# A change to a kernel

A Trainium2 kernel in raw Bass. Each change is traced through the code before it is run; then its result is given, and at the end why.

## The inputs

From the reference program:

~~~python
D_MODEL = 1024
BATCH = 1
SEQ = 1024
DEPTH = 1
D_MIX = 2 * D_MODEL
D_POOL = D_MIX // 2
D_MLSTM = D_MIX - D_POOL
POOL_WINDOWS = (2, 4, 8, 16)
N_POOL_GROUPS = len(POOL_WINDOWS)
POOL_GROUP_DIM = D_POOL // N_POOL_GROUPS
N_HEADS = 4
HEAD_DIM = D_MLSTM // N_HEADS
QKV_BLOCK = 4
N_QKV_BLOCKS = D_MLSTM // QKV_BLOCK
CONV_WIDTH = 5
CHUNK = 128
N_DIRS = 2
EPS = 1e-6
NEG_INF = -1e30
D_MIX_2 = D_MODEL
HEAD_DIM_2 = 64
W_A = D_MIX_2 // 4
W_B = D_MIX_2 // 4
W_C = D_MIX_2 - W_A - W_B
N_HEADS_A = W_A // HEAD_DIM_2
N_Q_HEADS = W_C // HEAD_DIM_2
GQA_GROUP = 4
N_KV_HEADS = N_Q_HEADS // GQA_GROUP
KV_W = N_KV_HEADS * HEAD_DIM_2
CONV_WIDTH_2 = 31
CONV_PAD = CONV_WIDTH_2 // 2
WINDOW = 128
BLOCK = 128
N_BUCKETS = 32
MAX_DISTANCE = 128
LN_EPS = 1e-5
NEG_INF_2 = -1e30
DEEPNORM_ALPHA = (2 * DEPTH) ** 0.25
DEEPNORM_BETA = (8 * DEPTH) ** -0.25
SPLITS = (W_A, W_A, W_A,
          W_B, W_B, W_B,
          W_C, KV_W, KV_W, W_C)
_drawn_inputs = setup_inputs
def setup_inputs(seed=0):
    out = dict(first_inputs(seed))
    for name, value in second_inputs(seed + 1).items():
        if name != "x":
            out[name + "_2"] = value
    return out
def setup_inputs(seed=0):
    import zlib
    import numpy as np
    out = dict(_drawn_inputs(seed))
    spreads = {}
    factors = {'conv_b': 3.953,
     'ln_in_b_2': 2.77,
     'gmlp_ln_g_2': 8.0,
     'gmlp_ln_b_2': 53.043,
     'b_spatial_2': 6.273,
     'conv_b_2': 8.0,
     'conv_ln_g_2': 8.0,
     'conv_ln_b_2': 39.963,
     'attn_sink_2': 64.0,
     'rel_bias_2': 5.475,
     'post_ln_b_2': 2.737}
    for name, (base, spread) in spreads.items():
        noise = np.random.default_rng([zlib.crc32(name.encode()), seed]).standard_normal(out[name].shape)
        drawn = base * np.exp(spread * noise) if base else spread * noise
        out[name] = __import__('jax').numpy.asarray(drawn.astype(out[name].dtype))
    for name, factor in factors.items():
        out[name] = (out[name] * factor).astype(out[name].dtype)
    return out
~~~

## The kernel

This version passes the check below. Parts that the changes do not touch are left out, as marked.

~~~python
from contextlib import ExitStack
import numpy as np
import concourse.bass as bass
from concourse import mybir
F32 = mybir.dt.float32
F32R = mybir.dt.float32r
ALU = mybir.AluOpType
ACT = mybir.ActivationFunctionType
AX_X = mybir.AxisListType.X
P = 128
S = 1024
D = 1024
NT = S // P
KT = D // P
HALF = 512
CW = 256
# ... lines 17 to 22 left out
NH = 4
HD = 256
TAPS = 5
NU = NH * NT * 2
ROWS = 2 * NH * NT
AUG = HD + 1
# ... lines 29 to 33 left out
RELS = 512
BAND = 3 * P
V_G, V_PS, V_CB, V_MH, V_SK, V_CW = 0, 8, 16, 24, 32, 40
# ... lines 37 to 40 left out
V_LG = V_GB + 2
V_LB = V_LG + 2
V_N = V_LB + 2
# ... lines 44 to 47 left out
def shape_constants():
# ... lines 49 to 61 left out
    hot = np.zeros((33, RELS), np.float32)
# ... lines 63 to 82 left out
def build(nc, I, out):
# ... lines 84 to 86 left out
    for _, _, layout in plan:
        first.append(first[-1] + size[layout])
    NCH = len(plan)
    W_POOL, W_OP, W_MX, W_MZ, W_OM, W_2 = 0, 8, 12, 16, 20, 24
# ... lines 91 to 113 left out
    nm_t = nc.dram_tensor("nmax", [ROWS, P], F32)
# ... lines 115 to 117 left out
    with ctx:
        def sb(name, shape, dt=F32):
            return ctx.enter_context(nc.sbuf_tensor(name, shape, dt))
        def region(kb4, *groups):
            found = []
            for group in groups:
                with ExitStack() as tmp:
                    found += [tmp.enter_context(nc.sbuf_tensor(n, s, t)) for n, s, t in group]
            sb(f"pad_{groups[0][0][0]}", [P, kb4])
            return found
        def sem(name):
            return ctx.enter_context(nc.semaphore(name))
        wraw = sb("wraw", [P, KT, CW])
# ... lines 131 to 144 stand in the diff
            [("glu", [P, 2, GPAD], F32), ("_h", [P, 6 * S - 2 * GPAD - 4], F32), ("agb", [P, 2, S], F32)],
        )
        xr, yp_hi, um, ym_hi, x2_hi, res = region(
# ... lines 148 to 157 left out
        def y2(j, part):
            if j < 4:
                return y2a[:, (j + 2) % 4, part, :]
            return (y2b, y2c)[j // 2 - 2][:, j % 2, part, :]
        (_k, vrow, vrow2, junk, relst, hot,
# ... lines 163 to 169 stand in the diff
         _a, wsr, wsT, sg, bb, bsb,
         pog, pob) = region(
            8976,
            [("_k", [P, 4 * XPAD], F32), ("vrow", [V_CW2, P], F32), ("vrow2", [V_N - V_CW2, P], F32), ("junk", [P, D], F32),
             ("relst", [8, RELS], F32), ("hot", [33, RELS], F32)],
            [("px", [P, 2, XPAD], F32), ("pta", [P, XPAD], F32), ("ptb", [P, XPAD], F32),
             ("sz", [P, 2, S], F32), ("yr", [P, 2, HALF], F32), ("pw", [P, 2, 2, CW], F32)],
            [("hst", [P, 2, NT, CW], F32)],
            [("cva", [P, 2, S], F32), ("mzs", [P, 2, HALF], F32), ("bd", [P, KT, P], F32),
# ... lines 179 to 185 stand in the diff
             ("rpc", [ROWS, 4], F32), ("rms8", [36, 4, NT], F32), ("rn", [ROWS, ROWS], F32)],
            [("hm", [P, 2, NT, CW], F32), ("gob", [P, D], F32), ("lgb", [P, D], F32), ("lbb", [P, D], F32),
             ("sqj", [P, HALF], F32)],
            [("kA", [P, S], F32), ("kB", [P, S], F32), ("vt", [P, NT, P], F32), ("qT2", [P, 2, S], F32),
             ("rbias", [P, 4, BAND], F32), ("sp", [P, 2, 2, SPW], F32), ("pT", [P, 2, BAND], F32)],
            [("_a", [P, 5 * S], F32), ("wsr", [P, 4, P], F32), ("wsT", [P, 4, P], F32), ("sg", [P, 2, HALF], F32),
             ("bb", [P, 2, P], F32), ("bsb", [P, 2, P], F32)],
            [("pog", [P, D], F32), ("pob", [P, D], F32)],
# ... lines 194 to 199 stand in the diff
        relw = sb("relw", [33, 8])
        VT = sb("VT", [P, V_N])
        wn = sb("wn", [P, 3, KT, 4])
        gbias = sb("gbias", [P, 2, 8])
        ones = sb("ones", [P, P])
# ... lines 205 to 207 left out
        rs = sb("rs", [P, NT])
        bn = sb("bn", [P, NT, 2, 6])
        mv = sb("mv", [P, NT, 2])
        den = sb("den", [P, 2, 2])
        sink = sb("sink", [P, 8])
        nsink = sb("nsink", [P, 8])
# ... lines 214 to 219 stand in the diff
        wide = [ctx.enter_context(nc.psum_tensor(f"wide{m}", [P, S], F32)) for m in range(2)]
# ... lines 221 to 233 stand in the diff
            "a_p a_pT a_cg a_y2hi a_vt a_out "
            "g_init g_bd g_bdh g_br g_P g_kw g_ymul g_ymlo g_gob g_xh g_out g_part g_nm g_sk"
        ).split()
# ... lines 237 to 239 left out
        def unit(n):
            h, p, d = n // 16, n % 16 // 2, n % 2
            ck = p if d == 0 else NT - 1 - p
            return h, p, d, ck, d * 32 + h * 8 + ck
# ... lines 244 to 250 stand in the diff
            return (2 * (n // 4) + n % 2, n % 4 // 2) if n >= 12 else (n // 2, n % 2)
        def yt_last(i):
            return hc0[:, 2 * i:2 * i + 2, :].rearrange("p a b -> p (a b)")
        def smz_last(i):
            return qT0[:, i // 2, (i % 2) * HALF:(i % 2 + 1) * HALF]
# ... lines 256 to 265 left out
        def y_tile(n):
# ... lines 267 to 269 left out
            g, hf, p, _ = piece(n - 8)
            return gated[g][:, p, hf * HALF:(hf + 1) * HALF], 4 + 2 * g + p, hf
        @block.sync
        def _(sp_):
# ... lines 274 to 289 left out
            rows = [("norm_in_g", 0), ("pool_scale", 0), ("conv_b", 0), ("mh_norm_w", 0), ("skip_w", 0)]
# ... lines 291 to 347 left out
            for n in range(16):
# ... lines 349 to 354 left out
                if n == 9:
                    sp_.wait_ge(s["v_r"], 1)
                    for d in range(2):
                        for a in range(2):
                            sp_.dma_start(rms8[32 * d:32 * d + 4, a, :],
                                          rp[32 * d:32 * d + 32, a:a + 1]
                                          ).then_inc(s["l_am"], 16)
                if n == 11:
# ... lines 363 to 372 stand in the diff
                if n == 0:
                    sp_.wait_ge(s["t_gate"], 1)
                    sp_.wait_ge(s["a_c"], KT)
                elif n <= 12:
                    sp_.wait_ge(s["g_ymul"], n)
                if n == 12:
                    sp_.wait_ge(s["t_inter"], 3 * 14)
                dst = smzb[:, :] if n < 12 else smz_last(n - 12)
                j, nh = head_quarter(n)
# ... lines 382 to 387 stand in the diff
            sp_.wait_ge(s["g_ymlo"], 16)
            sp_.dma_start(hm[:, 0, :, :], hpool_d[:, :, 2 * CW:3 * CW]).then_inc(s["l_h2"], 16)
            sp_.dma_start(gob[:, :], I["norm_out_g"].partition_broadcast(P)).then_inc(s["l_ln"], 16)
            sp_.dma_start(lgb[:, :], I["ln_in_g_2"].partition_broadcast(P)).then_inc(s["l_ln"], 16)
            sp_.dma_start(lbb[:, :], I["ln_in_b_2"].partition_broadcast(P)).then_inc(s["l_ln"], 16)
            wt(W_OM + 3)
            sp_.wait_ge(s["v_h2"], 2 * NT)
# ... lines 395 to 397 left out
            for t in range(NT):
                sp_.wait_ge(s["v_xh"], t + 1)
                if t < LATE:
                    sp_.wait_ge(s["g_xh"], t + 1)
                sp_.dma_start(res_d[:, t, :], h2[:, t, :]).then_inc(s["o_sp0" if t < 3 else "o_sp1"], 16)
            wt(W_AV)
            sp_.wait_ge(s["a_ss2"], 2 * NT)
            sp_.dma_start(wsr[:, :, :], I["w_spatial_2"][0].rearrange("h i j -> i h j")).then_inc(s["l_rows2"], 16)
            for h in range(4):
                sp_.dma_start(bsb[64 * (h % 2):64 * (h % 2) + 64, h // 2, :],
                              I["b_spatial_2"][0, h].partition_broadcast(64)).then_inc(s["l_rows2"], 16)
# ... lines 409 to 452 left out
        def _(g_):
            def split(w):
                g_.wait_ge(s["l_wraw"], 16 * (w + 1))
                if w != W_2:
                    if w >= 2:
                        g_.wait_ge(s["t_gemm"], done(w - 2))
                    g_.tensor_copy(whi[w % 2][:, :, :], wraw[:, :, :]).then_inc(s["w_hi"], 1)
                g_.wait_ge(s["w_hi"], w + 1)
                g_.tensor_tensor(wlo[w % 2][:, :, :], wraw[:, :, :], whi[w % 2][:, :, :].bitcast(F32),
                                 ALU.subtract).then_inc(s["w_lo"], 1)
# ... lines 463 to 477 left out
            for n in range(3):
                if n:
                    g_.wait_ge(s["t_bt"], 2 * n)
# ... lines 481 to 483 left out
            def heads_blocks(h):
                if h:
                    g_.wait_ge(s["t_hw"], 12 * h)
                else:
                    g_.wait_ge(s["o_mz0"], 128)
                    g_.wait_ge(s["o_mz1"], 128)
                for m in range(2):
                    expand(bdh[:, m, :], 2, 2 * h + m).then_inc(s["g_bdh"], 1)
            def weighted_keys(n):
                _, p, d, ck, r = unit(n)
                h = n // 16
                if p < NT - 1:
                    m = upd_of(h, p, d)
                    if m >= 2:
                        g_.wait_ge(s["t_upd"], m - 1)
# ... lines 499 to 553 stand in the diff
                g_.wait_ge(s["l_ln"], 48)
                g_.wait_ge(s["a_ss2"], NT * half + t + 1)
                sl = slice(half * HALF, (half + 1) * HALF)
                g_.tensor_tensor(h2[:, t, sl], h2[:, t, sl], gob[:, sl], ALU.mult).then_inc(s["g_gob"], 1)
            def offset(t, scaled, row, name):
                g_.wait_ge(s[scaled], t + 1)
                g_.tensor_tensor(h2[:, t, :], h2[:, t, :], row[:, :], ALU.add).then_inc(s[name], 1)
# ... lines 561 to 572 left out
            g_.wait_ge(s["o_sp0"], 48)
            g_.memset(glu[:, :, 0:PAD2], 0.0).then_inc(s["g_init"], 1)
            g_.memset(glu[:, :, PAD2 + S:GPAD], 0.0).then_inc(s["g_init"], 1)
# ... lines 576 to 580 left out
            def split_part(w, part):
# ... lines 582 to 588 left out
                ins = g_.tensor_tensor(wlo[w % 2][:, ks, :], wraw[:, ks, :], whi[w % 2][:, ks, :].bitcast(F32),
# ... lines 590 to 592 left out
            def sinks(x):
                g, _, p, _, _ = pair(x)
                g_.tensor_copy(sp[:, x % 2, :, BAND], nsink[:, 4 * g + 2 * p:4 * g + 2 * p + 2]
                               ).then_inc(s["g_sk"], 1)
            def scale_p(x):
                g, _, _, _, nb = pair(x)
# ... lines 599 to 625 left out
        def _(pe):
            last = {}
            def take(b, name, value):
                if b in last:
                    pe.wait_ge(s[last[b][0]], last[b][1])
                last[b] = (name, value)
                bank_of[name, value] = b
                return bank[b]
# ... lines 634 to 647 left out
            def group(w, i, hi, lo, name, value, between=None, ks=range(KT), ps=None):
                _, _, layout = plan[w]
# ... lines 650 to 681 left out
            pe.transpose(ps[:, V_CW2:V_N], vrow2[:, :], cst[0:V_N - V_CW2, C_ID:C_ID + V_N - V_CW2]
                         ).then_inc(s["t_vec"], 1)
            ring[1] = 1
            def turn_x(hf):
                for j in range(KT):
# ... lines 687 to 691 left out
                    mm.then_inc(s["t_x"], 1)
# ... lines 693 to 698 left out
            for g in range(4):
                for i in range(0 if g else 2, 4):
                    group(2 * g, i, u_hi, u_lo, "a_px", 4 * g + i + 1)
# ... lines 702 to 708 stand in the diff
                pe.wait_ge(s[f"l_pw{g % 2}"], 16 * (g // 2 + 1))
                for i in range(4):
# ... lines 711 to 716 left out
                    mm.then_inc(s["t_mix"], 1)
# ... lines 718 to 791 left out
            def headwise(h, i):
# ... lines 793 to 810 left out
                mm.then_inc(s["t_hw"], 1)
            def scores(h, b):
# ... lines 813 to 819 left out
                mm.then_inc(s["t_st"], 1)
            def turn_h(h, i):
                n = 4 * h + i
                mt, nh = head_quarter(n)[0] % 2, head_quarter(n)[1]
                pe.wait_ge(s["v_hn"], NT * (h + 1) if h < NH - 1 else NT * h + 4 * nh + 4)
# ... lines 825 to 832 left out
            def units(h):
                q, v = qTs[h % 2], vs[h % 2]
# ... lines 835 to 848 stand in the diff
                        ps = take((0, 4)[n % 2], "a_tmp", i + 1)
                        for k in range(2):
                            mm = pe.matmul(ps[:, 0:AUG], q[:, k, ck * P:(ck + 1) * P], Cst[:, d, k, :],
                                           start=(k == 0), stop=(k == 1))
                        mm.then_inc(s["t_inter"], 1)
# ... lines 854 to 860 left out
                    if h and n % 16 in TURN:
                        turn_h(h - 1, TURN[n % 16])
                    if h + 1 < NH:
                        for i in FILL.get(n % 16, ()) if n % 16 else ():
# ... lines 865 to 870 stand in the diff
                scores(0, b)
            pe.wait_ge(s["a_r"], 6)
            pe.wait_ge(s["v_r"], 4)
            ps = take(6, "v_cols", 1)
# ... lines 875 to 881 stand in the diff
            pe.wait_ge(s["g_ymlo"], 12)
            early = [group(W_OM, i, ym_hi, ym_lo, "v_h2", i + 1, ks=range(0, 6)) for i in range(4)]
            for i in range(2):
                turn_h(NH - 1, i)
# ... lines 886 to 889 left out
            pe.wait_ge(s["g_ymlo"], 14)
            def turn_x2(n):
                hf, j = n // 8, n % 8
                pe.wait_ge(s["v_xh"], 4 * hf + 4)
# ... lines 894 to 898 left out
            for i, (c, t) in enumerate(out_order()):
                if i == 4:
                    pe.wait_ge(s["g_ymlo"], 16)
# ... lines 902 to 980 left out
            def turn_p(x):
                _, _, _, _, nb = pair(x)
# ... lines 983 to 989 left out
            def weigh(x):
                g, _, _, lo, nb = pair(x)
# ... lines 992 to 1053 left out
        def filled(eng, t_name, t_value, name, value):
            eng.wait_ge(s[t_name], t_value)
            return bank[bank_of[name, value]]
        @block.vector
        def _(ve):
# ... lines 1059 to 1152 left out
            for j in range(KT):
# ... lines 1154 to 1160 left out
                for q in (0, 1, 3, 4):
                    sh = q - mid
                    a0, a1 = max(0, -sh), S - max(0, sh)
                    ins = ve.scalar_tensor_tensor(acc[:, a0:a1], um[:, j, a0 + sh:a1 + sh], tap(q), acc[:, a0:a1],
# ... lines 1165 to 1185 left out
            def rows_stage():
# ... lines 1187 to 1207 left out
                ve.wait_ge(s["l_am"], 64)
                for d, step in ((0, 1), (1, -1)):
                    r = slice(32 * d, 32 * d + 4)
                    chain(ve.tensor_tensor_scan(rms8[r, 2, ::step], rms8[r, 0, ::step], rms8[r, 1, ::step], 0.0,
# ... lines 1212 to 1218 stand in the diff
                ve.tensor_tensor(rb[:, :], nM[:, :], rb[:, :], ALU.subtract).then_inc(s["v_r"], 1)
            def decays():
# ... lines 1221 to 1224 left out
            def chunk_stats(h, n):
                ck = unit(n)[3]
                ve.wait_ge(s["v_h"], n + 1)
                ve.bn_stats(bn[:, ck, 0, :], hcs[h % 2][:, ck, :]).then_inc(s["v_bnv"], 1)
                stats[0] += 1
            def chunk_mean(n):
                ck = unit(n)[3]
                ve.wait_ge(s["v_bnv"], stats[0])
                ve.bn_aggr(mv[:, ck, :], bn[:, ck, 0, :]).then_inc(s["v_bnv"], 1)
                stats[0] += 1
# ... lines 1235 to 1240 stand in the diff
                                 ALU.subtract, ALU.mult).then_inc(s["v_hn"], 1)
            def mix_y(h, i):
                n = 4 * h + i
                j = V_MH + head_quarter(n)[0]
                if h == NH - 1:
# ... lines 1246 to 1248 left out
                    ve.scalar_tensor_tensor(y, ps[:, :], VT[:, j:j + 1], y, ALU.mult, ALU.add).then_inc(s["v_y1"], 1)
                    ve.wait_ge(s["v_y1"], 12 + 2 * i + 1)
                    ve.wait_ge(s["l_smz"], 16 * 16)
                    ve.tensor_tensor(y, y, smz_last(i), ALU.mult).then_inc(s["v_y1"], 1)
# ... lines 1253 to 1286 stand in the diff
                        sums = both[:, :, HD]
                        ve.wait_ge(s["v_tot"], n + 1)
# ... lines 1289 to 1293 left out
                        mark(ve.tensor_tensor(den[:, 0, :], den[:, 0, :], cols[:, 1, r0:r + 1:r - r0], ALU.max))
                        if p >= 5:
                            chunk_stats(h, n - 3)
# ... lines 1297 to 1302 stand in the diff
                            if p < NT // 2:
                                if m_ == 1 and e == 0 and h >= 2:
                                    ve.wait_ge(s["t_h"], 4 * (h - 1))
                                ins = ve.tensor_scalar(acc, both[:, e, 0:HD], den[:, 1, e:e + 1], None, ALU.mult)
                            else:
                                ve.wait_ge(s["v_h"], n - 1)
# ... lines 1309 to 1319 stand in the diff
                        for i in FILL.get(m_, ()):
                            if i >= 8:
# ... lines 1322 to 1326 left out
                ve.wait_ge(s["v_bnv"], stats[0])
                ve.tensor_scalar(v1_[:, :], mv[:, :, 1], EPS, None, ALU.add).then_inc(s["v_lnv"], 1)
            rows_stage()
            ve.wait_ge(s["o_mz0"], 128)
            ve.wait_ge(s["o_mz1"], 128)
# ... lines 1332 to 1338 stand in the diff
            for h in range(NH):
                units(h)
            roots(NH - 1)
# ... lines 1342 to 1347 left out
            def tile_norm(t, eps, value, gain, bias, done_name, late):
# ... lines 1349 to 1351 left out
                ve.tensor_scalar(v1_[:, t:t + 1], mv[:, t, 1:2], eps, None, ALU.add).then_inc(s["v_lnv"], 1)
# ... lines 1353 to 1356 left out
                if t < late:
                    ins = ve.tensor_scalar(h2[:, t, :], h2[:, t, :], rs[:, t:t + 1], None, ALU.mult)
                else:
                    ins = ve.scalar_tensor_tensor(h2[:, t, :], h2[:, t, :], rs[:, t:t + 1], bias[:, :],
# ... lines 1361 to 1370 left out
                tile_norm(t, v2_[:, t:t + 1], NT + NH + t + 1, lgb, lbb, "v_xh", LATE)
# ... lines 1372 to 1403 left out
            def conv2(q0, q1):
                for q in range(q0, q1):
                    for m in range(2):
                        src, acc = glu[:, m, q:q + S], wide[m][:, :]
                        w = VT[:, V_CW2 + 2 * q + m:V_CW2 + 2 * q + m + 1]
                        if q == 0:
                            ins = ve.tensor_scalar(acc, src, w, VT[:, V_CB2 + m:V_CB2 + m + 1], ALU.mult, ALU.add)
                        else:
                            ve.wait_ge(s["v_cv2"], 2 * q + m - 1)
                            dst = cacc[:, m, :] if q == TAPS2 - 1 else acc
                            ins = ve.scalar_tensor_tensor(dst, src, w, acc, ALU.mult, ALU.add)
# ... lines 1415 to 1419 left out
                ve.tensor_scalar(v1_[:, :], mv[:, :, 1], LN_EPS, None, ALU.add).then_inc(s["v_lnv"], 1)
# ... lines 1421 to 1464 left out
                    ve.tensor_tensor(src, src, sg[:, (n - 1) % 2, :], ALU.mult).then_inc(s["v_yab"], 1)
# ... lines 1466 to 1477 left out
            def pair_scores(x):
                g, n, p, _, nb = pair(x)
# ... lines 1480 to 1493 left out
            def gate_out(x):
                g, n, p, _, _ = pair(x)
# ... lines 1496 to 1547 left out
            def final_norm(t):
# ... lines 1549 to 1552 left out
                ve.tensor_scalar(v1_[:, t:t + 1], mv[:, t, 1:2], LN_EPS, None, ALU.add).then_inc(s["v_lnv"], 1)
# ... lines 1554 to 1557 left out
                ins = ve.reciprocal(rs[:, t:t + 1], sd[:, t:t + 1])
# ... lines 1559 to 1576 left out
        def _(ac):
# ... lines 1578 to 1587 left out
            def high_u(n):
                hf, j = n // 8, n % 8
                ps = filled(ac, "t_x", n + 1, "v_ulo", n + 1)
                ac.activation(u_hi[:, j, hf * HALF:(hf + 1) * HALF], ps[:, :], ACT.Copy,
                              scale=VT[:, V_G + j:V_G + j + 1]).then_inc(s["a_uhi"], 1)
# ... lines 1593 to 1603 left out
            ac.activation(whi[0][:, :, :], wraw[:, :, :], ACT.Copy).then_inc(s["w_hi"], 1)
# ... lines 1605 to 1614 left out
            for g in range(4):
                if g:
                    ac.wait_ge(s["t_mix"], 4 * g)
# ... lines 1618 to 1624 stand in the diff
                    ac.wait_ge(s["v_yr"], 4 * g)
                for i in range(4):
                    m, nh = i // 2, i % 2
                    ps = filled(ac, "t_gemm", first[2 * g + 1] + i + 1, "a_sz", 4 * g + i + 1)
# ... lines 1629 to 1655 left out
            for n in range(16):
# ... lines 1657 to 1676 left out
                if n == 9:
                    ac.wait_ge(s["v_rif"], 2)
                    ac.activation(rl[:, :], rl[:, :], ACT.Exp, scale=-1.0).then_inc(s["a_r"], 1)
                    ac.wait_ge(s["a_r"], 1)
                    ac.activation(rl[:, :], rl[:, :], ACT.Ln, bias=1.0).then_inc(s["a_r"], 1)
            def evac_features(h, i):
                if i == 0 and h >= 2:
                    ac.wait_ge(s["t_inter"], 14 * (h - 1))
                    ac.wait_ge(s["g_kw"], 14 * (h - 1))
# ... lines 1686 to 1695 left out
            def evac_scores(h, b):
                if h >= 2:
                    ac.wait_ge(s["g_P"], 16 * (h - 1))
                ps = filled(ac, "t_st", 2 * h + b + 1, "a_st", 2 * h + b + 1)
                ac.activation(STs[h % 2][:, 4 * b:4 * b + 4, :], ps[:, :].rearrange("p (c t) -> p c t", c=4), ACT.Copy
# ... lines 1701 to 1723 stand in the diff
                              scale=VT[:, V_SK + j:V_SK + j + 1]).then_inc(s["a_t1"], 1)
# ... lines 1725 to 1736 stand in the diff
                    _, p, d, _, r = unit(n)
# ... lines 1738 to 1745 stand in the diff
                        if n >= 4:
                            ac.wait_ge(s["v_h"], n - 3)
                        ac.activation(tmps[p % 2][:, d, :], ps[:, 0:AUG], ACT.Copy, scale=cols[:, 0, r:r + 1]
                                      ).then_inc(s["a_tmp"], 1)
                    if h == NH - 1 and m == 15:
                        for k in range(12, 16):
                            skip_part(k)
# ... lines 1753 to 1760 stand in the diff
                        for i in FILL.get(m, ()):
                            if i < 8:
# ... lines 1763 to 1771 stand in the diff
            ac.activation(r4[:, 0, :], nM[:, :], ACT.Exp, bias=rpc[:, 0:1]).then_inc(s["a_r"], 1)
# ... lines 1773 to 1778 stand in the diff
            for h in range(NH):
                units(h)
            ac.wait_ge(s["v_lnv"], NH)
# ... lines 1782 to 1784 left out
            def square_h(t, half=1):
                ac.wait_ge(s["v_h2"], 1 + out_order().index((2 * half + 1, t)))
# ... lines 1787 to 1790 left out
            def root_h(t):
                ac.wait_ge(s["v_lnv"], NH + t + 1)
# ... lines 1793 to 1888 left out
            for n in range(4):
                m, hf = n // 2, n % 2
                ps = filled(ac, "t_cv", 4 + n + 1, "a_cs", n + 1)
                ac.activation(gated[2][:, m, hf * HALF:(hf + 1) * HALF], ps[:, :], ACT.Silu,
                              scale=VT[:, V_LG + m:V_LG + m + 1], bias=VT[:, V_LB + m:V_LB + m + 1]
# ... lines 1894 to 1959 left out
~~~

## The check

Each version is built for the chip and then run in the instruction-level simulator with its race detector on. The run must end, and the outputs must be finite and agree with the reference within bounds. A version can fail by a data race, a semaphore race, a deadlock, NaN or inf, wrong values, a read of memory that it has not written, or a refusal by the build. The simulator fills memory that was never written with NaN and refuses most reads of bytes that still belong to an earlier tile.

## Change 1, to the kernel above

~~~diff
--- before.py
+++ after.py
@@ -131,14 +131,14 @@
         whi = [sb(f"whi{i}", [P, KT, CW], F32R) for i in range(2)]
         wlo = [sb(f"wlo{i}", [P, KT, CW], F32R) for i in range(2)]
         SL = KT * S
-        (u_hi, u_lo, qT0, qT1, kt0, kt1, v0, v1, ST0, ST1, Wb, brd, tmpj, smzb, h2, Q, y2a, _q, y2b, glu, _h, agb) = region(
+        (u_hi, u_lo, qT0, qT1, kt0, kt1, v0, v1, ST0, ST1, Wb, yt1, tmpj, smzb, h2, Q, y2a, _q, y2b, glu, _h, agb) = region(
             2 * SL,
             [("u_hi", [P, KT, S], F32R), ("u_lo", [P, KT, S], F32R)],
             [("qT0", [P, 2, S], F32), ("qT1", [P, 2, S], F32),
              ("kt0", [P, NT, HD], F32), ("kt1", [P, NT, HD], F32),
              ("v0", [P, NT, AUG], F32), ("v1", [P, NT, AUG], F32),
              ("ST0", [P, NT, P], F32), ("ST1", [P, NT, P], F32), ("Wb", [P, 2, P], F32),
-             ("brd", [P, 2, 2, P], F32), ("tmpj", [P, 2, AUG], F32),
+             ("yt1", [P, HALF], F32), ("tmpj", [P, 2, AUG], F32),
              ("smzb", [P, HALF], F32)],
             [("h2", [P, NT, D], F32), ("Q", [P, 4, NT * CW], F32)],
             [("y2a", [P, 4, 2, S], F32R), ("_q", [P, 2, NT * CW], F32), ("y2b", [P, 2, 2, S], F32R)],
@@ -163,7 +163,7 @@
          px, pta, ptb, sz, yr, pw,
          hst,
          cva, mzs, bd, bt, wg, ga,
-         hc0, Pm, kwb, bdh, Amat, hc1, Cst, tmpi, yt, gs, nM, cols,
+         hc0, Pm, kwb, bdh, Amat, hc1, Cst, tmpi, yt0, gs, nM, cols,
          rif, rl, rb, r4, rz, rp, rpc, rms8, rn,
          hm, gob, lgb, lbb, sqj,
          kA, kB, vt, qT2, rbias, sp, pT,
@@ -179,7 +179,7 @@
              ("bt", [P, 3, KT, P], F32), ("wg", [P, 24, 2, 8], F32), ("ga", [P, 16, 32], F32)],
             [("hc0", [P, NT, HD], F32), ("Pm", [P, 2, P], F32), ("kwb", [P, 2, HD], F32), ("bdh", [P, 2, P], F32),
              ("Amat", [P, KT, P], F32), ("hc1", [P, NT, HD], F32), ("Cst", [P, 2, 2, AUG], F32),
-             ("tmpi", [P, 2, AUG], F32), ("yt", [P, HALF], F32),
+             ("tmpi", [P, 2, AUG], F32), ("yt0", [P, HALF], F32),
              ("gs", [P, 2, 2, NH, NT], F32), ("nM", [ROWS, P], F32), ("cols", [P, 5, ROWS], F32)],
             [("rif", [ROWS, 2, P], F32), ("rl", [ROWS, P], F32), ("rb", [ROWS, P], F32),
              ("r4", [ROWS, 4, P], F32), ("rz", [ROWS, P], F32), ("rp", [ROWS, 2], F32),
@@ -194,6 +194,9 @@
         )
         hcs, tmps = (hc0, hc1), (tmpi, tmpj)
         gsum = cva[:, 0, :]
+        yts = (yt0, yt1)
+        def brd(q):
+            return wraw[:, q % 4, :].rearrange("p (d t) -> p d t", d=2)
         cst = sb("cst", [P, C_N])
         idn = cst[:, C_ID:C_ID + P]
         msk = sb("msk", [P, 2, P])
@@ -214,6 +217,7 @@
         nm = sb("nm", [P, 2, 2])
         v2_ = sb("v2_", [P, NT])
         ssb = sb("ssb", [P, NT])
+        nmr = sb("nmr", [P, NT])
         smx = sb("smx", [P, 2, 2])
         rcx = sb("rcx", [P, 2, 2])
         bank = [ctx.enter_context(nc.psum_tensor(f"bank{i}", [P, 512], F32)) for i in range(4)]
@@ -221,13 +225,13 @@
         bank += [wide[i // 2][:, i % 2 * 512:(i % 2 + 1) * 512] for i in range(4)]
         names = (
             "l_wraw l_cst l_mask l_hot l_rows l_wn l_gb l_wg l_pw0 l_pw1 l_xh0 l_xh1 l_h0 l_h1 l_h2 l_h3 "
-            "l_smz l_br0 l_br1 l_am l_mp l_ln l_rows2 l_rb0 l_rb1 l_kB l_po "
-            "o_rel o_band o_nm o_h0 o_h1 o_mz0 o_mz1 o_sp0 o_sp1 o_out "
+            "l_smz l_br0 l_br1 l_br2 l_br3 l_am l_ln l_rows2 l_rb0 l_rb1 l_kB l_po "
+            "o_rel o_band o_h0 o_h1 o_mz0 o_mz1 o_sp0 o_sp1 o_out "
             "w_hi w_lo "
-            "t_vec t_rel t_x t_gemm t_mix t_bt t_gate t_rows t_cols t_hw t_st t_upd t_inter "
+            "t_vec t_x t_gemm t_mix t_bt t_gate t_rows t_hw t_st t_upd t_inter "
             "t_intra t_h t_x2 t_sp t_cv t_vt t_sc t_pt t_pv "
             "v_chain v_vec v_var v_xn v_ulo v_px v_yr v_ylo v_hp v_glu v_conv v_gs v_r v_rif v_cols v_hw v_C "
-            "v_tot v_h v_hn v_y1 v_h2 v_lnv v_xh v_x2lo v_bnv v_ln2 v_ug v_sp v_yab v_cv2 v_s v_rc "
+            "v_tot v_h v_hn v_y1 v_h2 v_lnv v_nmr v_xh v_x2lo v_bnv v_ln2 v_ug v_sp v_yab v_cv2 v_s v_rc "
             "v_o v_cg v_pT v_y2lo v_r2 v_gain v_out "
             "a_rel a_ss a_sd a_uhi a_px a_sz a_yhi a_um a_c a_mz a_bt a_r a_hq a_st a_W a_tmp a_t1 "
             "a_ymhi a_ss2 a_x2hi a_q a_av a_wsT a_glu a_k a_f a_cs "
@@ -244,7 +248,9 @@
         def upd_of(h, p, d):
             return h * 14 + p * 2 + d
         FILL = {m: (m,) for m in range(12)}
-        TURN = {4: 0, 7: 1, 10: 2, 13: 3}
+        TURN = {4: 0, 7: 1, 10: 2, 12: 3}
+        GATE_MUL = {16 * h + m + 3: 4 * (h - 1) + i for h in range(1, NH) for m, i in TURN.items()}
+        GATE_LOW = {16 * h + m + 5: 4 * (h - 1) + i for h in range(1, NH) for m, i in TURN.items()}
         def feature_tile(w, i):
             return (i % 2, i // 2) if w in (W_POOL, W_BA, W_Q1) else (i // 2, i % 2)
         def head_quarter(n):
@@ -363,10 +369,10 @@
                     sp_.wait_ge(s["v_r"], 2)
                     for d in range(2):
                         sp_.dma_start(rpc[32 * d:32 * d + 32, 0:1],
-                                      rms8[32 * d:32 * d + 4, 3, :]).then_inc(s["l_mp"], 16)
+                                      rms8[32 * d:32 * d + 4, 3, :]).then_inc(s["l_am"], 16)
                 if n == 13:
                     sp_.wait_ge(s["v_r"], 3)
-                    sp_.dma_start(nm_t.ap(), nM[:, :]).then_inc(s["o_nm"], 16)
+                    sp_.dma_start(nm_t.ap(), nM[:, :]).then_inc(s["o_rel"], 16)
             sp_.wait_ge(s["o_mz0"], 128)
             sp_.wait_ge(s["o_mz1"], 128)
             for n in range(16):
@@ -382,6 +388,7 @@
                 sp_.dma_start(dst, smz_d[:, j, nh * HALF:(nh + 1) * HALF]).then_inc(s["l_smz"], 16)
             sp_.wait_ge(s["g_kw"], 3 * 14)
             sp_.dma_start(kt0[:, :, :], hpool_d[:, :, 0:CW]).then_inc(s["l_h0"], 16)
+            sp_.wait_ge(s["a_W"], NU)
             wt(W_OM + 2)
             sp_.wait_ge(s["t_h"], 16)
             sp_.dma_start(hm[:, 1, :, :], hpool_d[:, :, CW:2 * CW]).then_inc(s["l_h1"], 16)
@@ -499,55 +506,52 @@
                     g_.tensor_scalar(kwb[:, m % 2, :], kts[h % 2][:, ck, :], cols[:, 2, r:r + 1], 1.0,
                                      ALU.mult, ALU.mult).then_inc(s["g_kw"], 1)
             def masked(q):
-                g_.wait_ge(s[f"l_br{q % 2}"], 16 * (q // 2 + 1))
-                g_.tensor_tensor(brd[:, q % 2, :, :], brd[:, q % 2, :, :], msk[:, :, :], ALU.add
-                                 ).then_inc(s["g_br"], 1)
+                g_.wait_ge(s[f"l_br{q % 4}"], 16 * (q // 4 + 1))
+                g_.tensor_tensor(brd(q), brd(q), msk[:, :, :], ALU.add).then_inc(s["g_br"], 1)
             def gate_mul(n):
                 g_.wait_ge(s["v_y1"], n + 1)
                 g_.wait_ge(s["l_smz"], 16 * (n + 1))
-                g_.tensor_tensor(yt[:, :], yt[:, :], smzb[:, :], ALU.mult).then_inc(s["g_ymul"], 1)
+                y = yts[n % 2][:, :]
+                g_.tensor_tensor(y, y, smzb[:, :], ALU.mult).then_inc(s["g_ymul"], 1)
             def gate_low(n):
                 j, nh = head_quarter(n)
                 sl = slice(nh * HALF, (nh + 1) * HALF)
-                y = yt[:, :] if n < 12 else yt_last(n - 12)
+                y = yts[n % 2][:, :] if n < 12 else yt_last(n - 12)
                 g_.wait_ge(s["a_ymhi"], n + 1)
                 g_.tensor_tensor(ym_lo[:, j, sl], y, ym_hi[:, j, sl].bitcast(F32), ALU.subtract
                                  ).then_inc(s["g_ymlo"], 1)
             def units(h):
                 g_.wait_ge(s["a_hq"], 8 * (h + 1))
                 g_.wait_ge(s["v_cols"], 1)
-                weighted_keys(16 * h)
                 for n in range(16 * h, 16 * h + 16):
                     _, _, _, ck, _ = unit(n)
-                    m = n % 16
-                    if n % 2 == 0 and n < 62:
-                        masked(n // 2 + 1)
-                    if m < 15:
-                        weighted_keys(n + 1)
-                    if m == 0:
+                    if n % 16 == 0:
                         g_.wait_ge(s["a_st"], 2 * (h + 1))
                     g_.wait_ge(s["a_W"], n + 1)
                     if n >= 2:
                         g_.wait_ge(s["t_intra"], n - 1)
                     g_.tensor_tensor(Pm[:, n % 2, :], STs[h % 2][:, ck, :], Wb[:, n % 2, :], ALU.mult
                                      ).then_inc(s["g_P"], 1)
-                    if h and m - 1 in TURN:
-                        gate_mul(4 * (h - 1) + TURN[m - 1])
-                    if h and m - 2 in TURN:
-                        gate_low(4 * (h - 1) + TURN[m - 2])
+                    weighted_keys(n)
+                    if n % 2 == 0 and n < 62:
+                        masked(n // 2 + 1)
+                    if n in GATE_MUL:
+                        gate_mul(GATE_MUL[n])
+                    if n in GATE_LOW:
+                        gate_low(GATE_LOW[n])
             split(W_MX + 5)
             split(W_MX + 6)
             split(W_MX + 7)
             split(W_OM)
             heads_blocks(0)
             g_.wait_ge(s["l_mask"], 16)
+            split(W_OM + 1)
             masked(0)
-            split(W_OM + 1)
             for h in range(NH):
                 if h + 1 < NH:
                     heads_blocks(h + 1)
                 units(h)
-            for n in range(4 * NH - 4, 4 * NH):
+            for n in range(4 * NH - 5, 4 * NH):
                 gate_low(n)
             split(W_OM + 2)
             def gain(t, half):
@@ -702,7 +706,7 @@
                 if g == 0:
                     pe.wait_ge(s["l_hot"], 32)
                     ps = ring_x("a_rel", 1)
-                    pe.matmul(ps[0:8, :], relw[:, :], hot[:, :], start=True, stop=True).then_inc(s["t_rel"], 1)
+                    pe.matmul(ps[0:8, :], relw[:, :], hot[:, :], start=True, stop=True).then_inc(s["t_vec"], 1)
                 for i in range(4):
                     group(2 * g + 1, i, u_hi, u_lo, "a_sz", 4 * g + i + 1)
                 pe.wait_ge(s["v_px"], 2 * g + 2)
@@ -835,14 +839,6 @@
                 pe.wait_ge(s["v_hw"], 4 * h + 4)
                 for n in range(16 * h, 16 * h + 16):
                     _, p, d, ck, r = unit(n)
-                    if p < NT - 1:
-                        m = upd_of(h, p, d)
-                        pe.wait_ge(s["g_kw"], m + 1)
-                        for k in range(2):
-                            ps = take(2 + k, "v_C", 2 * m + k + 1)
-                            mm = pe.matmul(ps[:, 0:AUG], kwb[:, m % 2, k * P:(k + 1) * P], v[:, ck, :],
-                                           start=True, stop=True)
-                        mm.then_inc(s["t_upd"], 1)
                     if p:
                         i = upd_of(h, p - 1, d)
                         pe.wait_ge(s["v_C"], 2 * i + 2)
@@ -865,6 +861,14 @@
                             headwise(h + 1, i)
                         if n % 16 in (12, 13):
                             scores(h + 1, n % 16 - 12)
+                    if p < NT - 1:
+                        m = upd_of(h, p, d)
+                        pe.wait_ge(s["g_kw"], m + 1)
+                        for k in range(2):
+                            ps = take(2 + k, "v_C", 2 * m + k + 1)
+                            mm = pe.matmul(ps[:, 0:AUG], kwb[:, m % 2, k * P:(k + 1) * P], v[:, ck, :],
+                                           start=True, stop=True)
+                        mm.then_inc(s["t_upd"], 1)
             for i in range(12):
                 headwise(0, i)
             for b in range(2):
@@ -875,7 +879,7 @@
             for n in range(4):
                 pe.transpose(ps[:, n * ROWS:(n + 1) * ROWS], r4[:, n, :], cst[0:ROWS, C_ID:C_ID + ROWS])
             pe.matmul(ps[:, 4 * ROWS:5 * ROWS], ones[0:ROWS, :], rn[:, :], start=True, stop=True
-                      ).then_inc(s["t_cols"], 1)
+                      ).then_inc(s["t_rows"], 1)
             del free[2:]
             for h in range(NH):
                 units(h)
@@ -1212,7 +1216,7 @@
                                                 ALU.max, ALU.add))
                 chain(ve.tensor_copy(rms8[0:4, 3, 1:NT], rms8[0:4, 2, 0:NT - 1]))
                 ve.tensor_copy(rms8[32:36, 3, 0:NT - 1], rms8[32:36, 2, 1:NT]).then_inc(s["v_r"], 1)
-                ve.wait_ge(s["l_mp"], 32)
+                ve.wait_ge(s["l_am"], 96)
                 chain(ve.tensor_scalar(nM[:, :], rl[:, :], rpc[:, 0:1], -1.0, ALU.max, ALU.mult))
                 chain(ve.tensor_copy(rpc[fw, 1:2], nM[fw, P - 1:P]))
                 chain(ve.tensor_copy(rpc[bw, 1:2], nM[bw, 0:1]))
@@ -1235,6 +1239,9 @@
             def roots(h):
                 ve.wait_ge(s["a_sd"], NT + h + 1)
                 chain(ve.reciprocal(rs[:, :], sd[:, :]))
+                if h < NH - 1:
+                    ve.scalar_tensor_tensor(nmr[:, :], mv[:, :, 0], -1.0, rs[:, :], ALU.mult, ALU.mult
+                                            ).then_inc(s["v_nmr"], 1)
             def norm_h(h, t):
                 hc = hcs[h % 2]
                 ve.tensor_scalar(hc[:, t, :], hc[:, t, :], mv[:, t, 0:1], rs[:, t:t + 1],
@@ -1253,34 +1260,40 @@
                     return
                 ps = filled(ve, "t_h", n + 1, "v_y1", n + 1)
                 ve.wait_ge(s["a_t1"], n + 1)
-                ve.scalar_tensor_tensor(yt[:, :], ps[:, :], VT[:, j:j + 1], yt[:, :], ALU.mult, ALU.add
+                y = yts[n % 2][:, :]
+                ve.scalar_tensor_tensor(y, ps[:, :], VT[:, j:j + 1], y, ALU.mult, ALU.add
                                         ).then_inc(s["v_y1"], 1)
+            def state(h, n):
+                _, p, d, ck, r = unit(n)
+                if p == NT - 1:
+                    return
+                m = upd_of(h, p, d)
+                if p:
+                    ve.wait_ge(s["t_inter"], upd_of(h, p - 1, d) + 1)
+                    ve.wait_ge(s["v_C"], 2 * m - 2)
+                elif h:
+                    ve.wait_ge(s["t_inter"], 14 * h)
+                for k in range(2):
+                    pu = filled(ve, "t_upd", m + 1, "v_C", 2 * m + k + 1)
+                    if p:
+                        ins = ve.scalar_tensor_tensor(Cst[:, d, k, :], Cst[:, d, k, :], cols[:, 4, r:r + 1],
+                                                      pu[:, 0:AUG], ALU.mult, ALU.add)
+                    else:
+                        ins = ve.tensor_copy(Cst[:, d, k, :], pu[:, 0:AUG])
+                    ins.then_inc(s["v_C"], 1)
             def units(h):
                 for n in range(16 * h, 16 * h + 16):
                     _, p, d, ck, r = unit(n)
                     m_ = n % 16
                     t = tmps[p % 2][:, d, :]
-                    if p < NT - 1:
-                        m = upd_of(h, p, d)
-                        if p:
-                            ve.wait_ge(s["t_inter"], upd_of(h, p - 1, d) + 1)
-                            ve.wait_ge(s["v_C"], 2 * m - 2)
-                        elif h:
-                            ve.wait_ge(s["t_inter"], 14 * h)
-                        for k in range(2):
-                            pu = filled(ve, "t_upd", m + 1, "v_C", 2 * m + k + 1)
-                            if p:
-                                ins = ve.scalar_tensor_tensor(Cst[:, d, k, :], Cst[:, d, k, :], cols[:, 4, r:r + 1],
-                                                              pu[:, 0:AUG], ALU.mult, ALU.add)
-                            else:
-                                ins = ve.tensor_copy(Cst[:, d, k, :], pu[:, 0:AUG])
-                            ins.then_inc(s["v_C"], 1)
                     ps = filled(ve, "t_intra", n + 1, "v_tot", n + 1)
                     if p:
                         ve.wait_ge(s["a_tmp"], upd_of(h, p - 1, d) + 1)
                         ve.tensor_tensor(t, ps[:, 0:AUG], t, ALU.add).then_inc(s["v_tot"], 1)
                     else:
                         ve.tensor_copy(t, ps[:, 0:AUG]).then_inc(s["v_tot"], 1)
+                    if d == 0:
+                        state(h, n)
                     if d:
                         r0 = unit(n - 1)[4]
                         both = tmps[p % 2]
@@ -1297,6 +1310,7 @@
                             chunk_stats(h, n - 2)
                         ve.wait_ge(s["v_chain"], count[0])
                         chain(ve.reciprocal(den[:, 1, :], den[:, 0, :]))
+                        state(h, n)
                         for e in range(2):
                             at = unit(n - 1 + e)[3]
                             acc = hcs[h % 2][:, at, :]
@@ -1309,11 +1323,8 @@
                                 ins = ve.scalar_tensor_tensor(acc, both[:, e, 0:HD], den[:, 1, e:e + 1], acc,
                                                               ALU.mult, ALU.add)
                             ins.then_inc(s["v_h"], 1)
-                    if h and m_ < 4:
-                        if m_ == 0:
-                            roots(h - 1)
-                        norm_h(h - 1, 2 * m_)
-                        norm_h(h - 1, 2 * m_ + 1)
+                    if h and m_ == 0:
+                        roots(h - 1)
                     if h and m_ in TURN:
                         mix_y(h - 1, TURN[m_])
                     if h + 1 < NH:
@@ -1332,7 +1343,7 @@
             decays()
             for i in range(4):
                 evac_tokens(0, i)
-            ps = filled(ve, "t_cols", 1, "v_cols", 1)
+            ps = filled(ve, "t_rows", 2, "v_cols", 1)
             ve.tensor_copy(cols[:, :, :], ps[:, 0:5 * ROWS].rearrange("p (q r) -> p q r", q=5)
                            ).then_inc(s["v_cols"], 1)
             ve.wait_ge(s["v_cols"], 1)
@@ -1618,7 +1629,7 @@
                 for i in range(0 if g else 2, 4):
                     pooled(g, i)
                 if g == 0:
-                    ps = filled(ac, "t_rel", 1, "a_rel", 1)
+                    ps = filled(ac, "t_vec", 2, "a_rel", 1)
                     ac.activation(relst[:, :], ps[0:8, :], ACT.Copy).then_inc(s["a_rel"], 1)
                     ac.wait_ge(s["o_rel"], 16)
                 else:
@@ -1701,23 +1712,26 @@
                               ).then_inc(s["a_st"], 1)
             def spread(q):
                 r0, r1 = unit(2 * q)[4], unit(2 * q + 1)[4]
-                if q >= 2:
-                    ac.wait_ge(s["a_W"], 2 * q - 2)
+                if q >= 4:
+                    ac.wait_ge(s["a_W"], 2 * q - 6)
+                else:
+                    ac.wait_ge(s["o_rel"], 32)
+                    ac.wait_ge(s["w_lo"], W_OM + 2)
                 rows = bass.AP(nm_t, r0 * P, [[0, P], [(r1 - r0) * P, 2], [1, P]])
-                ac.dma_start(brd[:, q % 2, :, :], rows).then_inc(s[f"l_br{q % 2}"], 16)
+                ac.dma_start(brd(q), rows).then_inc(s[f"l_br{q % 4}"], 16)
             def weight(n):
                 _, _, d, _, r = unit(n)
                 q = n // 2
                 ac.wait_ge(s["g_br"], q + 1)
                 if n >= 2:
                     ac.wait_ge(s["g_P"], n - 1)
-                ac.activation(Wb[:, n % 2, :], brd[:, q % 2, d, :], ACT.Exp, bias=cols[:, 3, r:r + 1]
+                ac.activation(Wb[:, n % 2, :], brd(q)[:, d, :], ACT.Exp, bias=cols[:, 3, r:r + 1]
                               ).then_inc(s["a_W"], 1)
             def skip_part(n):
                 j, nh = head_quarter(n)
-                y = yt[:, :] if n < 12 else yt_last(n - 12)
-                if 0 < n < 12:
-                    ac.wait_ge(s["g_ymlo"], n)
+                y = yts[n % 2][:, :] if n < 12 else yt_last(n - 12)
+                if 1 < n < 12:
+                    ac.wait_ge(s["g_ymlo"], n - 1)
                 if n == 12:
                     ac.wait_ge(s["t_h"], 12)
                 ac.activation(y, cc[:, j, nh * HALF:(nh + 1) * HALF], ACT.Copy,
@@ -1725,12 +1739,17 @@
             def high_y(n):
                 j, nh = head_quarter(n)
                 if n < 12:
-                    y = yt[:, :]
+                    y = yts[n % 2][:, :]
                     ac.wait_ge(s["g_ymul"], n + 1)
                 else:
                     y = yt_last(n - 12)
                     ac.wait_ge(s["v_y1"], 12 + 2 * (n - 12) + 2)
                 ac.activation(ym_hi[:, j, nh * HALF:(nh + 1) * HALF], y, ACT.Copy).then_inc(s["a_ymhi"], 1)
+            def norm_h(h, t):
+                hc = hcs[h % 2]
+                ac.wait_ge(s["v_nmr"], h + 1)
+                ac.activation(hc[:, t, :], hc[:, t, :], ACT.Identity, bias=nmr[:, t:t + 1], scale=rs[:, t:t + 1]
+                              ).then_inc(s["v_hn"], 1)
             def units(h):
                 weight(16 * h)
                 for n in range(16 * h, 16 * h + 16):
@@ -1738,8 +1757,8 @@
                     m = n % 16
                     if m < 15:
                         weight(n + 1)
-                    if n % 2 == 0 and n // 2 + 2 < NU // 2:
-                        spread(n // 2 + 2)
+                    if n % 2 and n // 2 + 4 < NU // 2:
+                        spread(n // 2 + 4)
                     if p:
                         i = upd_of(h, p - 1, d)
                         ps = filled(ac, "t_inter", i + 1, "a_tmp", i + 1)
@@ -1753,8 +1772,11 @@
                     if h and m == 0:
                         ac.wait_ge(s["v_lnv"], h)
                         root(sd[:, :], v1_[:, :])
-                    if h and m - 1 in TURN:
-                        high_y(4 * (h - 1) + TURN[m - 1])
+                    if h and m in (1, 2, 3):
+                        for t in {1: (0, 1), 2: (2, 3, 4), 3: (5, 6, 7)}[m]:
+                            norm_h(h - 1, t)
+                    if n in GATE_MUL:
+                        high_y(GATE_MUL[n])
                     if h and m + 1 in TURN:
                         skip_part(4 * (h - 1) + TURN[m + 1])
                     if h + 1 < NH:
@@ -1763,9 +1785,6 @@
                                 evac_features(h + 1, i)
                         if m in (12, 13):
                             evac_scores(h + 1, m - 12)
-            ac.wait_ge(s["o_nm"], 16)
-            spread(0)
-            spread(1)
             for i in range(8):
                 evac_features(0, i)
             ac.wait_ge(s["v_r"], 3)
@@ -1773,6 +1792,8 @@
             ac.activation(r4[:, 1, :], rb[:, :], ACT.Exp).then_inc(s["a_r"], 1)
             ac.activation(r4[:, 2, :], r4[:, 3, :], ACT.Exp, bias=rpc[:, 1:2]).then_inc(s["a_r"], 1)
             ac.activation(rpc[:, 2:3], rpc[:, 0:1], ACT.Exp, bias=rpc[:, 1:2]).then_inc(s["a_r"], 1)
+            for q in range(4):
+                spread(q)
             for b in range(2):
                 evac_scores(0, b)
             ac.wait_ge(s["v_cols"], 1)
~~~

### Trace

1. Hunks in order.
 - Layout: `brd` [P,2,2,P] becomes `yt1` [P,HALF], both 512 floats; `yt` becomes `yt0`. `brd(q)` is now row `q % 4` of `wraw`.
 - `nmr` [P,NT] is added (32 bytes).
 - Names: `l_mp`, `o_nm`, `t_rel`, `t_cols` go; `l_br2`, `l_br3`, `v_nmr` come.
 - `TURN` entry 13 becomes 12; `GATE_MUL` and `GATE_LOW` are new.
 - SP: `l_mp` folds into `l_am`, `o_nm` into `o_rel`; `a_W >= NU` is added before `wt(W_OM + 2)`.
 - GpSimd: new order in `units`, `masked(0)` after `split(W_OM + 1)`, tail range from 11.
 - PE: update matmuls move to the end of a step; `t_rel` becomes `t_vec`, `t_cols` becomes `t_rows`.
 - DVE: `state` is split out and placed later; head norms for h<3 leave.
 - ACT: `norm_h`, four-slot `spread`, two-slot `skip_part` and `high_y`.

2. Merged semaphores: can a wait be met by the wrong increment? `l_am` gets four DMAs (64). The two `rpc` DMAs follow `v_r >= 2`, which DVE gives after its `l_am` 64 wait, so 64 cannot be mixed and 96 means all six. `o_rel` gets 16 from the relst store, awaited by ACT before it produces `rl`; the `nM` store needs `v_r` 3, which depends on `rl`. So 32 is exact. `t_vec` 1 then 2, and `t_rows` 1 then 2, are both incremented by PE in order. The earlier `t_rows` increment is in left-out lines; the value 2 assumes there is exactly one.

3. `brd` inside `wraw`. Who last used those bytes? `split(W_OM+1)` reads `wraw` twice on GpSimd; the second read gives `w_lo` 22 = `W_OM + 2` and follows a `w_hi` wait on the first. `spread(0..3)` waits for `w_lo` 22 and `o_rel` 32. The next writer is `wt(W_OM + 2)`, behind `a_W >= 64`, and every weight waited for `g_br`, so DMA, mask and read are all finished.

4. Slots of `brd`. `spread(4)` at ACT n=1 waits `a_W` 2, meaning weights 0 and 1, the users of slot 0; weights 0 to 2 are already issued. `spread(11)` at n=15 waits 16, and weight 15 was issued at n=14. The last is n=55, q=31, waiting `a_W` 56. The mask waits 16·(q//4+1) on `l_br{q%4}`: q=4 asks 32, q=31 asks 128, eight DMAs on `l_br3`. One DMA per semaphore is in flight, because refilling a slot requires the weights that waited for the mask of its previous load.

5. Does startup cycle? GpSimd does `heads_blocks(0)`, `split(W_OM+1)`, then `masked(0)`, which waits on ACT's spread. ACT's spread waits on that split. The split needs its weight DMA and older GEMMs. SP's smz loop at n=1 waits on `g_ymul`, and no weight load is in that loop, so the load of `W_OM+1` lies before it. PE `headwise(0, i)` is drained by ACT before the spreads and by DVE. No cycle appears.

6. Update path in a middle step, n=16h+6 (p=3, d=0, m=14h+6). GpSimd: P(n) after `a_W` n+1, then `weighted_keys(n)` waiting `t_upd` m-1. PE: inter needs `v_C` 2i+2 with i=m-2, given by `state(n-2)`; then intra, headwise, update with `g_kw` m+1. DVE: tot, then `state(n)` waiting `t_upd` m+1. Each wait points to an earlier step or earlier within the step. At p=7 `state` returns and PE skips the update. `v_C` increments stay 2m+k+1 in order, and the RAW wait 2m-2 is the end of `state` for m-2.

7. Could PE block before its update on something DVE does after `state`? At step 4 PE does `turn_h`, then `headwise(4)`, then the update; DVE drains the turn in `mix_y`, after `state(4)`. If those two shared a bank, this would hang. The bank choices in `turn_h`, `headwise` and `scores` are left out. The visible `del free[2:]` suggests a two-bank alternation: then headwise takes the bank of `headwise(3)`, drained at ACT step 3, and `headwise(5)` waits only for DVE step 4. At step 12, `scores(·,0)` would take the bank of `headwise(11)`, drained at DVE step 11. Under that reading it is free; the unseen lines keep a residual risk.

8. Norms on ACT. `nmr` = -mean·rs and Identity gives rs·x + nmr, the same value as before. DVE `roots(h-1)` at step 0 first chains the reciprocal. The old code read `rs` right after that same call, but is it ordered? Chained instructions in `rows_stage` feed one another with no other wait, so `chain` itself must wait. ACT waits `v_nmr` h at steps 1 to 3: two, three and three tiles, eight `v_hn` increments. PE's turn at step 4 waits NT·h. `rs` and `nmr` are rewritten next head, after DVE's `mix_y` saw `t_h`, which saw `v_hn`. The last head's `v_hn` comes from DVE after that, so the two incrementers are ordered. The `hc` tiles were complete before the `v_lnv` that root used.

9. Double `yt`. For h=1, turns are at steps 4, 7, 10, 12. `skip_part` runs at steps 3, 6, 9, 11; `mix_y` at 4, 7, 10, 12; `gate_mul` and `high_y` at 7, 10, 13, 15; `gate_low` at 9, 12, 15 and step 1 of the next head. `skip_part(2)` waits `g_ymlo` 1, that is `gate_low(0)`, the previous user of `yt0`. `skip_part(3)` waits for `gate_low(1)`, the previous user of `yt1`. Slot reuse is exact.

10. That last wait looks backwards: ACT step 11 waits on GpSimd step 12. Does GpSimd step 12 need ACT beyond it? It needs `a_W` 13 local, weight(12), issued at the start of ACT step 11 before the skip; `t_intra` from step 10; `t_upd` 11, the update of step 10; `masked` for slot q=7 local, spread at ACT step 7; and `a_ymhi` 2 from ACT step 10. None lies after the skip. Likewise ACT step 9 waits on GpSimd step 9, whose weight(9) was issued at step 8. `high_y` at step 7 waits on GpSimd step 7, after P(7), whose weight was issued at step 6. These close.

11. The end. `GATE_LOW` for n=11 falls at 65, outside the loop, and the tail `range(4 * NH - 5, 4 * NH)` starts at 11. n=3 and n=7 land at 33 and 49, inside. `skip_part(12)` waits `t_h` 12, which the turn at step 12 supplies before m=15. `high_y(11)` at n=63 precedes the tail's `gate_low(11)`. SP's smz loads still wait for `g_ymul` n.

12. `yt1` sits at float 14608 of its region, over Q and y2b later. First write is `skip_part(1)` in head 1, long after the u GEMMs. Last read is `gate_low(11)`, upstream of `h2`. The later writers of Q are in left-out lines, but they consume results of `h2`. ACT Identity with [P,1] bias and scale is a form the Trainium skill's ScalarE page allows.

13. Weighing. No printed line gives a race, cycle or wrong count. The riskiest new access is the spread DMA into `wraw`, closed by `ac.wait_ge(s["w_lo"], W_OM + 2)` at the start and `sp_.wait_ge(s["a_W"], NU)` at the end. What remains is the unseen bank choice of step 7, where a deadlock would be the first failure. The forecast is a pass.

Verdict before the run: it passes the check (chance of passing: 82 in 100).

### Result

The version passed the check. It also gave the right result on a Trainium2 chip.

## Why change 1 passed

A near version deadlocked:

~~~text
DeadlockException: Deadlock detected!
simulate(): machine quiescent with 24 timeline(s) still parked — deadlock:
  core 0 I-11737: parked on SemWait { wait: SyncWait { sync_type: semaphore, id: 138, ant_name: Some("w_lo"), wait_mode: sem_ge_imm, wait_value: Some(22), wait_reg: None }, receive_overhead_ns: 4 }
  core 0 I-203: parked on SemWait { wait: SyncWait { sync_type: semaphore, id: 239, ant_name: Some("g_ymul"), wait_mode: sem_ge_imm, wait_value: Some(1), wait_reg: None }, receive_overhead_ns: 0 }
[cut]
~~~

From that version to this one:

~~~diff
--- before.py
+++ after.py
@@ -546,6 +546,6 @@
             heads_blocks(0)
             g_.wait_ge(s["l_mask"], 16)
+            split(W_OM + 1)
             masked(0)
-            split(W_OM + 1)
             for h in range(NH):
                 if h + 1 < NH:
@@ -1716,4 +1716,5 @@
                     ac.wait_ge(s["a_W"], 2 * q - 6)
                 else:
+                    ac.wait_ge(s["o_rel"], 32)
                     ac.wait_ge(s["w_lo"], W_OM + 2)
                 rows = bass.AP(nm_t, r0 * P, [[0, P], [(r1 - r0) * P, 2], [1, P]])
@@ -1785,7 +1786,4 @@
                         if m in (12, 13):
                             evac_scores(h + 1, m - 12)
-            ac.wait_ge(s["o_rel"], 32)
-            for q in range(4):
-                spread(q)
             for i in range(8):
                 evac_features(0, i)
@@ -1795,4 +1793,6 @@
             ac.activation(r4[:, 2, :], r4[:, 3, :], ACT.Exp, bias=rpc[:, 1:2]).then_inc(s["a_r"], 1)
             ac.activation(rpc[:, 2:3], rpc[:, 0:1], ACT.Exp, bias=rpc[:, 1:2]).then_inc(s["a_r"], 1)
+            for q in range(4):
+                spread(q)
             for b in range(2):
                 evac_scores(0, b)
~~~

The easiest place to break is the startup handover of `wraw`, whose bytes now hold `brd(q)`. `spread(0)` to `spread(3)` overwrite them, so each waits for `w_lo` at `W_OM + 2` = 22, meaning that `split(W_OM + 1)` has finished reading. That makes the GpSimd order decisive: `masked(0)` waits for `l_br0` at 16, which only `spread(0)` supplies.

In the near version `masked(0)` stood before `split(W_OM + 1)`. ACT waited for the split, and GpSimd, being a strict FIFO queue, could not reach the split past `masked(0)`. The message shows a wait on `w_lo` 22, likely ACT's in `spread(0)`, and one on `g_ymul` 1, likely SP's in the smz loop at `n == 1`, which is a consequence. The GpSimd wait is not among the printed lines; the code closes the cycle.

Here `split(W_OM + 1)` comes first, so `w_lo` reaches 22 without any spread. In the kernel before the change `brd` lay outside `wraw` and the spreads needed no `w_lo`, so the old order was harmless.

Later reloads are ordered by `a_W` at `2 * q - 6`, and `sp_.wait_ge(s["a_W"], NU)` holds back the next weight load. The rule, that a wait needs an increment not queued behind it, is from the code and the skill pages' in-order queues. The chip run was also right.

The trace in hindsight. The forecast was right. Step 5 decided it: `split(W_OM+1)` before `masked(0)`, with the spreads behind the split; step 3 had given the `w_lo` 22 that makes this order necessary.

Step 7 rested on left-out bank choices, step 8 on the unprinted body of `chain`, step 2 on one unseen `t_rows` increment, and step 12 on unseen later writers of Q. The result settles the possible hang of step 7 and shows no fault in the others under this check.

To carry over. When a buffer is moved onto bytes that another engine still reads, and the fill waits for that reader, check that the reader's instruction is queued ahead of every wait on its own engine that needs the fill.
